# A change to a kernel

A Trainium2 kernel in Tile for eight cores. Each change is traced through the code before it is run; then its result is given, and at the end why.

## The inputs

From the reference program:

~~~python
D_MODEL = 2048
BATCH = 1
SEQ = 256
DEPTH = 1
CHUNK = 64
EPS = 1e-6
ATTN_HEADS = 16
ATTN_KV_HEADS = 2
ATTN_HEAD_DIM = 64
ATTN_GROUP = ATTN_HEADS // ATTN_KV_HEADS
ATTN_WIDTH = ATTN_HEADS * ATTN_HEAD_DIM
ATTN_KV_WIDTH = ATTN_KV_HEADS * ATTN_HEAD_DIM
WINDOW = 128
WINDOW_CHUNKS = WINDOW // CHUNK
HG_WIDTH = D_MODEL - ATTN_WIDTH
HG_EXPAND = 128
HG_HEADS = HG_WIDTH // HG_EXPAND
HG_KEY_DIM = HG_EXPAND
HG_VAL_DIM = HG_WIDTH // HG_HEADS
HG_KEY_WIDTH = HG_HEADS * HG_KEY_DIM
D_MIX = ATTN_WIDTH + HG_WIDTH
D_FF = 5632
CONV_WIDTH = 3
SPLIT_SIZES = (ATTN_WIDTH, ATTN_KV_WIDTH, ATTN_KV_WIDTH, HG_KEY_WIDTH, HG_KEY_WIDTH, HG_WIDTH, HG_WIDTH)
SPLIT_POINTS = tuple(int(s) for s in np.cumsum(SPLIT_SIZES)[:-1])
D_IN_PROJ = int(sum(SPLIT_SIZES))
kernel_name = "hybrid_swa_hgrn2_convffn"
_drawn_inputs = setup_float32
def setup_float32(seed: int = 0) -> dict:
    key = jax.random.key(0)
    ks = jax.random.split(key, 16)
    nrm = jax.random.normal
    return {
        "x": nrm(ks[0], (BATCH, SEQ, D_MODEL), jnp.float32),
        "attn_norm": 1.0 + 0.02 * nrm(ks[1], (DEPTH, D_MODEL), jnp.float32),
        "w_in": nrm(ks[2], (DEPTH, D_MODEL, D_IN_PROJ), jnp.float32) * D_MODEL ** -0.5,
        "q_norm": 1.0 + 0.02 * nrm(ks[3], (DEPTH, ATTN_HEAD_DIM), jnp.float32),
        "k_norm": 1.0 + 0.02 * nrm(ks[4], (DEPTH, ATTN_HEAD_DIM), jnp.float32),
        "attn_sinks": 0.5 * nrm(ks[5], (DEPTH, ATTN_HEADS), jnp.float32),
        "hg_lb_logits": 0.5 * nrm(ks[6], (DEPTH + 1, HG_KEY_WIDTH), jnp.float32),
        "hg_norm": 1.0 + 0.02 * nrm(ks[7], (DEPTH, HG_VAL_DIM), jnp.float32),
        "w_out": nrm(ks[8], (DEPTH, D_MIX, D_MODEL), jnp.float32) * D_MIX ** -0.5,
        "ffn_norm": 1.0 + 0.02 * nrm(ks[9], (DEPTH, D_MODEL), jnp.float32),
        "w_ffn_up": nrm(ks[10], (DEPTH, D_MODEL, 2 * D_FF), jnp.float32) * D_MODEL ** -0.5,
        "ffn_conv_w": nrm(ks[11], (DEPTH, CONV_WIDTH, 2 * D_FF), jnp.float32) * CONV_WIDTH ** -0.5,
        "ffn_conv_b": 0.01 * nrm(ks[12], (DEPTH, 2 * D_FF), jnp.float32),
        "w_ffn_down": nrm(ks[13], (DEPTH, D_FF, D_MODEL), jnp.float32) * D_FF ** -0.5,
    }
def setup_float32(seed=0):
    import zlib
    import numpy as np
    out = dict(_drawn_inputs(seed))
    spreads = {}
    factors = {'attn_norm': 3.967,
     'q_norm': 8.0,
     'k_norm': 8.0,
     'attn_sinks': 8.0,
     'hg_norm': 6.236,
     'ffn_norm': 11.593,
     'ffn_conv_b': 24.499}
    for name, (base, spread) in spreads.items():
        noise = np.random.default_rng([zlib.crc32(name.encode()), seed]).standard_normal(out[name].shape)
        drawn = base * np.exp(spread * noise) if base else spread * noise
        out[name] = __import__('jax').numpy.asarray(drawn.astype(out[name].dtype))
    for name, factor in factors.items():
        out[name] = (out[name] * factor).astype(out[name].dtype)
    return out
def setup_inputs():
    return {k: jnp.asarray(v).astype(jnp.bfloat16) for k, v in setup_float32(0).items()}
~~~

## The kernel

This version passes the check below. Parts that the changes do not touch are left out, as marked.

~~~python
import numpy as np
import ml_dtypes
from concourse import mybir
import concourse.bass as bass
from concourse.replica_groups import get_dma_mask_from_physical, logical_to_physical_core_id
BF = mybir.dt.bfloat16
F32 = mybir.dt.float32
ACT = mybir.ActivationFunctionType
ALU = mybir.AluOpType
AX = mybir.AxisListType
ENG = mybir.EngineType
ALL = ("core_a", "core_b", "hbm")
COLS = ("hbm", "core_a", "core_b")
GROUPS = [list(range(8))]
EPS = 1e-6
LEVELS = [64, 32, 16, 8, 4]
def input_shard_spec():
    return {
# ... lines 19 to 23 left out
        "ffn_norm": (None, COLS),
# ... lines 25 to 29 left out
def _masks():
# ... lines 31 to 33 left out
    for i, L in enumerate(LEVELS):
        same = (s // (2 * L)) == (t // (2 * L))
# ... lines 36 to 38 left out
def _dist():
# ... lines 40 to 42 left out
    for blk, (toff, soff) in enumerate([(0, 0), (128, 0), (128, 128)]):
# ... lines 44 to 47 left out
        d[:, blk, :] = np.where(ok, np.abs(tt - ss), BIG)
    return d
def kernel(tc, ins, outs):
    nc = tc.nc
    V, S, G, T, Q = nc.vector, nc.scalar, nc.gpsimd, nc.tensor, nc.sync
    out = outs[0][0]
    cb_np = np.concatenate([np.eye(128, dtype=np.float32), _masks().reshape(128, -1), _dist().reshape(128, -1)], 1)
    cb_d = nc.inline_tensor(cb_np.astype(ml_dtypes.bfloat16), name="constb")
    heads = np.arange(16).reshape(8, 1, 2)
    sl_np = np.broadcast_to(-(2.0 ** (-8.0 * (heads + 1) / 16.0)), (8, 128, 2)).astype(np.float32)
    sl_d = nc.inline_tensor(np.ascontiguousarray(sl_np), name="slopes")
    gpid = G.partition_id()
    with tc.sbuf_pool(name="sb", bufs=1) as sb, tc.psum_pool(name="ps", bufs=8) as ps:
        early = tc.sbuf_pool(name="early", bufs=1)
        ep = early.__enter__()
        def tile(shape, dt, name, pool=None):
            return (pool or ep).tile(shape, dt, name=name)
        def bank(shape=(128, 512), dt=F32):
            return ps.tile(list(shape), dt, name="bank", tag="bank")
# ... lines 67 to 80 stand in the diff
            nsem[0] += 1
            return cc.sems[nsem[0] - 1]
        def send(dst, src):
            sem = next_sem()
            inc = cc.remote_dma_broadcast_einops(dst[:], src[:], remote_sem=sem, repeat="R p f -> S p R f")
            cc.wait_inc(sem, inc, acquire=[dst[:]])
        def swap(dst, src):
            sem = next_sem()
            for arm in tc.SwitchCoreId([ENG.Pool], n=128):
                me = arm.logical % 8
                peer = logical_to_physical_core_id(arm.logical - me + (me ^ 1))
                mask = get_dma_mask_from_physical(int(arm), peer)
                assert bin(mask).count("1") == 16
                cc.remote_dma(dst[:], src[:], remote_sem=sem, pid=peer % 8, routing_id=arm.pa.rid, dma_engine_mask=mask)
            cc.wait_inc(sem, 16, acquire=[dst[:]])
        def after(load, gate):
            tc.add_manual_dep(load.ins, gate.ins.name,
                              mybir.DependencyInfo(mybir.DependencyClass.Sync, mybir.DependencyReason.DATA), reason="load order")
        pa = tc.sbuf_pool(name="pa", bufs=1)
        pp = pa.__enter__()
        x_sb = tile([128, 2, 1024], BF, "x_sb", pp)
        xr = ins["x"][0].rearrange("(a p) c -> p a c", p=128)
        cb = tile([128, 1280], BF, "cb")
        an = tile([128, 8], BF, "an")
        Q.dma_start(out=x_sb[:, 0, :], in_=xr[:, 0, :])
        S.dma_start(out=x_sb[:, 1, :], in_=xr[:, 1, :])
        S.dma_start(out=cb[:, 0:128], in_=cb_d[:, 0:128])
        S.dma_start(out=an[:], in_=ins["attn_norm"][0].rearrange("(p t) -> p t", p=128))
        S.preload_act_table_set("natural_log_exp_and_others")
        pid = Q.partition_id()
        kvh = pid // 4
        ident = cb[:, 0:128]
        wi = ins["w_in"][0].rearrange("(p t) c -> p t c", p=128)
        pair = pid // 2
        wring = [tile([128, 8, 256], BF, f"wring{i}", pp) for i in range(3)]
        w_kv = tile([128, 8, 2, 64], BF, "w_kv", pp)
        def load_w(slot, off, t0=0, t1=8):
            return Q.dma_start(out=wring[slot][:, t0:t1], in_=wi[:, t0:t1, bass.ds(pair * 256 + off, 256)])
# ... lines 119 to 125 stand in the diff
        gq = tile([128, 64], BF, "gq")
        gk = tile([128, 64], BF, "gk")
        sink = tile([128, 2], BF, "sink")
        nsl = tile([128, 2], F32, "nsl")
        fn = tile([128, 2], BF, "fn", sb)
        with nc.allow_non_contiguous_dma(reason="small vectors"):
            G.dma_start(out=nsl[:], in_=sl_d[bass.ds(gpid, 1), :, :].rearrange("o p h -> (o p) h"))
            G.dma_start(out=lb2[:], in_=ins["hg_lb_logits"][:, :].rearrange("l p -> p l"))
# ... lines 134 to 142 stand in the diff
        NA, NB = 384, 320
        wupA = [tile([128, 8, 2, NA], BF, f"wupA{j}", sb) for j in range(2)]
        wupB = [tile([128, 8, 2, NB], BF, f"wupB{j}", sb) for j in range(2)]
# ... lines 146 to 152 stand in the diff
            if part == 0:
                return Q.dma_start(out=wupA[j][:, ss, ab, :], in_=wu[:, ss, j, ab, bass.ds(pid * 704, NA)])
            return Q.dma_start(out=wupB[j][:, ss, ab, :], in_=wu[:, ss, j, ab, bass.ds(pid * 704 + NA, NB)])
        def load_down(part):
            if part < 4:
                ss = slice(part * 2, part * 2 + 2)
                return Q.dma_start(out=wdA[:, ss], in_=wd[0:384].rearrange("(p i) s c -> p s i c", i=3)[:, ss])
# ... lines 160 to 166 stand in the diff
        def load_conv():
# ... lines 168 to 180 stand in the diff
        V.memset(warm[:], 0.0)
        ones = tile([128, 256], F32, "ones", sb)
        V.memset(ones[:], 1.0)
        onesb = tile([128, 128], BF, "onesb")
        V.memset(onesb[:], 1.0 / 128.0)
        lnx = tile([128, 2], F32, "lnx")
        ssx = tile([128, 2], F32, "ssx")
        identf = tile([128, 128], F32, "identf", sb)
        vown = V.partition_id() % 2
        voth = 1 - vown
        V.tensor_copy(out=identf[:], in_=ident)
        def spin(n):
            pw = bank()
            for _ in range(n):
                T.matmul(pw[:, 0:256], warm[:, 0:128], warm[:], start=True, stop=True)
        spin(15)
        E = tile([128, 8, 256], F32, "E")
# ... lines 198 to 204 stand in the diff
            pt = bank((128, 2, 256), BF)
            for a in range(2):
                for tt in range(2):
                    T.transpose(pt[:, tt, a * 128:(a + 1) * 128], x_sb[:, a, q * 2 + tt::8], ident)
            V.tensor_tensor(xT[:, q * 2:q * 2 + 2, :], pt[:], an[:, q * 2:q * 2 + 2].unsqueeze(2).to_broadcast([128, 2, 256]),
                            ALU.mult)
        def fmul(out_, a, b, e=V):
            e.tensor_tensor(out_, a, b, ALU.mult)
        def proj(slot, between=None):
            p = bank()
            for t in range(8):
                for blk in range(2):
                    mm = T.matmul(p[:, blk * 256:(blk + 1) * 256], wring[slot][:, t, blk * 128:(blk + 1) * 128], xT[:, t, :],
                                  start=(t == 0 and blk == 0), stop=(t == 7), skip_group_check=True)
                if between and t == 3:
                    between()
            return p, mm
        def tok_proj(w, n, between=None):
            p = bank()
            for a in range(2):
                if between and a == 1:
                    between()
                for t in range(8):
                    mm = T.matmul(p[:, a * n:(a + 1) * n], xT[:, t, a * 128:(a + 1) * 128], w(t),
                                  start=(a == 0 and t == 0), stop=(t == 7), skip_group_check=True)
            return p, mm
        s_ = {n: tile([128, 256], F32, "s_" + n, pp) for n in ("f", "kv", "q", "hq")}
        s_["i"], s_["g"] = s_["f"], s_["kv"]
        def evac_cols(n, p):
            return S.copy(s_[n][:], p[:, bass.ds(soth * 256, 256)])
        def evac_tok(n, p):
            for a in range(2):
                src = p[:, a * 128:(a + 1) * 128] if n == "kv" else p[:, bass.ds(soth * 128 + a * 256, 128)]
                e_ = S.activation(s_[n][:, a * 128:(a + 1) * 128], src, ACT.Copy, scale=rstd[:, a:a + 1])
            return e_
# ... lines 240 to 276 stand in the diff
        S.activation(lbe[:], lbd[:], ACT.Exp)
        ln1l = tile([128, 1], F32, "ln1l")
        S.activation(ln1l[:], lbe[:], ACT.Ln, bias=1.0)
# ... lines 280 to 294 stand in the diff
        S.activation(ef[:], zf[:], ACT.Exp, scale=-1.0)
        l1f = tile([128, 256], F32, "l1f")
# ... lines 297 to 320 stand in the diff
            for a in range(2):
# ... lines 322 to 338 stand in the diff
            cv = cn[:].rearrange("p (n l) -> p n l", l=2 * L)
            dv = D[:, i, :].rearrange("p (n l) -> p n l", l=2 * L)
            ref = bv[:, :, L - 1:L].to_broadcast([128, 128 // L, L])
# ... lines 342 to 348 stand in the diff
        def xlevel(i, L, e):
            xv = X[:, i, :].rearrange("p (n l) -> p n l", l=2 * L)
# ... lines 351 to 442 stand in the diff
        for a in range(2):
            sl = slice(a * 128, (a + 1) * 128)
            pA, pB = bank(), bank()
            pAB.append((pA, pB))
            for i in range(6):
                dst = pA[:, i * 128:(i + 1) * 128] if i < 4 else pB[:, (i - 4) * 128:(i - 3) * 128]
                if i < 5:
                    T.matmul(dst, X[:, i + 1, sl], X[:, i + 1, sl], start=True, stop=True)
                else:
                    T.matmul(dst, X[:, 7, sl], X[:, 6, sl], start=True, stop=True)
            if a == 0:
                T.matmul(pB[:, 256:384], X[:, 0, 0:128], X[:, 0, 128:256], start=True, stop=True)
        def lmask(a):
# ... lines 456 to 470 stand in the diff
        gz = tile([128, 256], F32, "gz", m2)
        PT = tile([128, 6, 128], BF, "PT", m2)
        ptp = bank((128, 6, 128), BF)
# ... lines 474 to 485 stand in the diff
        s2o = tile([128, 256], BF, "s2o", m2)
        mixA = tile([128, 256], BF, "mixA", m2)
        va = [iv[:, a, 128:256] for a in range(2)]
        poa = [bank(), bank()]
        for h in range(2):
            T.matmul(poa[h][:, 0:128], va[0], PT[:, h * 3, :], start=True, stop=True)
            T.matmul(poa[h][:, 128:256], va[0], PT[:, h * 3 + 1, :], start=True, stop=False)
            T.matmul(poa[h][:, 128:256], va[1], PT[:, h * 3 + 2, :], start=False, stop=True)
        T.matmul(po_h[:, 128:256], iv[:, 0, 0:128], PC[:], start=True, stop=False)
        for i in range(6):
            T.matmul(po_h[:, 128:256], iv[:, 1, 0:128], PL[1][:, i, :], start=False, stop=(i == 5))
        pso = bank()
        g_mixA = S.copy(mixA[0:64, :], poa[0][0:64, 0:256])
        V.tensor_copy(out=mixA[64:128, :], in_=poa[1][64:128, 0:256])
# ... lines 500 to 506 stand in the diff
        S.activation(lo_[:], lo_[:], ACT.Exp, scale=-0.5)
        mixH = tile([128, 256], BF, "mixH", m2)
        g_mix = V.tensor_tensor(mixH[:], gz[:], lo_[:], ALU.mult)
        send(mH, mixH)
        after(load_up(0, 1, 0, 1), g_mix)
        load_up(0, 1, 1, 0)
        px = [bank(), bank()]
        for j in range(2):
            for a in range(2):
                T.matmul(px[j][:, a * 128:(a + 1) * 128], xo[:, a, j::2], ident, start=(a == 0), stop=False)
# ... lines 517 to 523 stand in the diff
        pst = bank()
        for j in range(2):
            for r in range(8):
                T.matmul(px[j][:, 0:256], wo[:, 8 + r, j::2], mH[:, r, :], start=False, stop=(r == 7))
            V.tensor_scalar(x2g[j][:, 0:256], px[j][:, 0:256], fnf[:, j:j + 1], None, ALU.mult)
            S.activation(s2x[:, j, :], px[j][:, 0:256], ACT.Square)
            if j == 0:
                send(h2[0], x2g[0])
        spin(5)
        for a in range(2):
            for j in range(2):
                T.matmul(pst[:, a:a + 1], s2x[:, j, a * 128:(a + 1) * 128], onesb[:, 0:1], start=(j == 0), stop=(j == 1))
        V.tensor_copy(out=x2g[1][:, 256:258], in_=pst[:, 0:2])
# ... lines 537 to 542 stand in the diff
        for ab in range(2):
            for sh in range(2):
                load_up(1, 0, ab, sh)
        for j in range(2):
            S.copy(x2f[:, j, :], px[j][:, 0:256])
        pu = [bank() for _ in range(6)]
        def up_half(i, j, first, last):
            for s in range(8):
                q = _col_block(s)
                if i < 5:
                    for ab in range(2):
                        w = wupA[j][:, q, ab, i:384:3] if i < 3 else wupB[j][:, q, ab, i - 3:256:2]
                        mm = T.matmul(pu[i][:, ab * 256:(ab + 1) * 256], w, h2[j][:, s, 0:256],
                                      start=(first and s == 0 and ab == 0), stop=(last and s == 7), skip_group_check=True)
                else:
                    mm = T.matmul(pu[i][:, 0:256], wum[j][:, q].rearrange("p b c -> p (b c)"), h2[j][:, s, 0:256],
                                  start=(first and s == 0), stop=(last and s == 7))
            return mm
        r2B = tile([128, 256], F32, "r2B", sb)
        def r2_bcast():
            st2 = tile([128, 4], F32, "st2", m2)
            V.tensor_reduce(st2[:], h2[1][:, :, 256:260].rearrange("p r a -> p a r"), AX.X, ALU.add)
            st = tile([128, 2], F32, "st", m2)
            V.tensor_tensor(st[:], st2[:, 0:2], st2[:, 2:4], ALU.add)
            S.activation(st[:], st[:], ACT.Ln, scale=1.0 / 16.0, bias=EPS)
            r2 = tile([128, 2], F32, "r2", m2)
            S.activation(r2[:], st[:], ACT.Exp, scale=-0.5)
            S.preload_act_table_set("silu_and_others")
            diag2 = tile([128, 2, 128], F32, "diag2", m2)
            for a in range(2):
                V.tensor_scalar(diag2[:, a, :], identf[:], r2[:, a:a + 1], None, ALU.mult)
            r2_ps = bank()
            for a in range(2):
                T.matmul(r2_ps[:, a * 128:(a + 1) * 128], ones[:, 0:128], diag2[:, a, :], start=True, stop=True)
# ... lines 577 to 579 left out
        for ab in range(2):
            for sh in range(2):
                load_up(1, 1, ab, sh)
        r2_bcast()
        mm = up_half(0, 1, False, True)
        cwAf = tile([128, 4, 2, 3], F32, "cwAf", sb)
        V.tensor_copy(out=cwAf[:], in_=cwA[:])
        cwBf = tile([128, 4, 2, 2], F32, "cwBf", sb)
        V.tensor_copy(out=cwBf[:], in_=cwB[:])
        cwmf = tile([128, 4], F32, "cwmf", sb)
        V.tensor_copy(out=cwmf[:], in_=cwm[:])
# ... lines 591 to 596 left out
        G.memset(uss[:, :, :, 0:2], 0.0)
        def wc(i, k, ab):
            if i < 3:
                return cwAf[:, k, ab, i:i + 1]
            return cwBf[:, k, ab, i - 3:i - 2] if i < 5 else cwmf[:, k:k + 1]
        cs = {}
        def scale_tap(i):
            nab = 2 if i < 5 else 1
            V.tensor_tensor(uss[:, i, 0:nab, 2:258], pu[i][:, 0:nab * 256].rearrange("p (b t) -> p b t", b=nab),
                            r2B[:].unsqueeze(1).to_broadcast([128, nab, 256]), ALU.mult)
            c = cs[i] = tile([128, nab, 256], F32, f"c{i}", fp)
            for ab in range(nab):
                S.activation(c[:, ab, :], uss[:, i, ab, 2:258], ACT.Identity, scale=wc(i, 2, ab), bias=wc(i, 3, ab))
        def taps(i):
            nab = 2 if i < 5 else 1
            c = cs[i]
            for ab in range(nab):
                for k in (1, 0):
                    V.scalar_tensor_tensor(c[:, ab, :], uss[:, i, ab, k:k + 256], wc(i, k, ab), c[:, ab, :], ALU.mult, ALU.add)
            np_ = 128 if i < 5 else 64
            si = tile([np_, 256], F32, f"si{i}", fp)
            S.activation(si[:], c[0:np_, 0, :], ACT.Silu)
            return si
        def gate(i, si):
            c = cs[i]
            if i < 5:
                other = c[:, 1, :]
            else:
                bm = tile([64, 256], F32, "bm", fp)
                V.tensor_copy(out=bm[:], in_=c[64:128, 0, :])
# ... lines 627 to 633 stand in the diff
                up_half(i, 0, True, False)
            if i >= 1:
                mm = up_half(i, 1, False, True)
            if i < 4:
                after(load_down(i * 2), mm)
                load_down(i * 2 + 1)
            if i == 1:
                for j in range(2):
                    G.tensor_copy(out=wum[j][:], in_=wupB[j][:, :, :, 256:320])
            if i == 2:
                x2t = tile([128, 2, 256], F32, "x2t", sb)
                x2t_ps = bank()
                for a in range(2):
                    for j in range(2):
                        T.transpose(x2t_ps[:, a * 256 + j * 128:a * 256 + (j + 1) * 128], x2f[:, j, a * 128:(a + 1) * 128], identf[:])
                S.copy(x2t[:].rearrange("p a (q j) -> p a j q", j=2),
                       x2t_ps[:].rearrange("p (a j q) -> p a j q", a=2, j=2))
            if si is not None:
                gate(i - 1, si)
            scale_tap(i)
            si = taps(i)
        gate(5, si)
        py = [bank() for _ in range(2)]
        def down(a, tiles):
# ... lines 658 to 665 stand in the diff
            for arm in tc.SwitchCoreId([ENG.Pool], n=128):
                me = arm.logical % 8
                core = [logical_to_physical_core_id(arm.logical - me + r_) for r_ in range(8)]
                if me == 0:
                    inc = sum(bin(get_dma_mask_from_physical(core[r_], core[0])).count("1") for r_ in range(1, 8))
                    cc.wait_inc(sem, inc, acquire=[yg[a][:]])
                else:
                    cc.remote_dma(yg[a][:, me, :], yg[a][:, 0, :], remote_sem=sem, pid=core[0] % 8, routing_id=arm.pa.rid,
                                  dma_engine_mask=get_dma_mask_from_physical(int(arm), core[0]))
            for hb in range(2):
                Q.dma_start(out=out[a * 128:(a + 1) * 128, hb * 1024:(hb + 1) * 1024].rearrange("p (m c) -> p m c", m=4),
                            in_=yg[a][:, hb::2, :])
        down(0, range(0, 4))
        down(1, range(0, 3))
        down(0, range(4, 6))
        collect(0)
# ... lines 682 to 684 left out
        coll.__exit__(None, None, None)
        order.__exit__(None, None, None)
~~~

## The check

Each version is built for the chip and then run in the instruction-level simulator with its race detector on. The run must end, and the outputs must be finite and agree with the reference within bounds. A version can fail by a data race, a semaphore race, a deadlock, NaN or inf, wrong values, a read of memory that it has not written, or a refusal by the build. The simulator fills memory that was never written with NaN and refuses most reads of bytes that still belong to an earlier tile. Tile gives a tile its slot at its first write; tiles of one tag take their slots in the order in which the code first writes them, while other ready work may be reordered; a deadlock over slots is found when the kernel is built.

## Change 1, to the kernel above

~~~diff
--- before.py
+++ after.py
@@ -67,14 +67,14 @@
         mA = tile([128, 8, 256], BF, "mA", sb)
         mH = tile([128, 8, 256], BF, "mH", sb)
         h2 = [tile([128, 8, 256], BF, "h20", sb), tile([128, 8, 260], BF, "h21", sb)]
-        acts = [tile([128, 8, 256], BF, f"act{i}", sb) for i in range(5)] + [tile([64, 8, 256], BF, "actm", sb)]
+        acts = [tile([128, 8, 256], BF, f"act{i}", sb) for i in range(5)] + [tile([128, 8, 256], BF, "actm", sb)]
         yg = [tile([128, 8, 256], BF, f"yg{a}", sb) for a in range(2)]
         rst = tile([128, 2], F32, "rst")
         rcv = {n: tile([128, 256], F32, "r_" + n) for n in ("f", "hq", "kv", "q", "i", "g")}
         recv_bufs = [rst, *rcv.values(), mA, mH, *h2, *acts, *yg]
         order = tc.manual_schedule(engines={ENG.PE, ENG.Activation, ENG.DVE, ENG.SP, ENG.Pool})
         order.__enter__()
-        coll = tc.collective(replica_groups=GROUPS, shared_outs=[t_[:] for t_ in recv_bufs], sems=len(recv_bufs))
+        coll = tc.collective(replica_groups=GROUPS, shared_outs=[t_[:] for t_ in recv_bufs], sems=len(recv_bufs) + 1)
         cc = coll.__enter__()
         nsem = [0]
         def next_sem():
@@ -119,7 +119,7 @@
         load_w(0, 2304)
         Q.dma_start(out=w_kv[:, :, 0, :], in_=wi[:, :, bass.ds(kvh * 64 + 1024, 64)])
         Q.dma_start(out=w_kv[:, :, 1, :], in_=wi[:, :, bass.ds(kvh * 64 + 1152, 64)])
-        load_w(1, 0)
+        q_load = load_w(1, 0)
         Q.dma_start(out=cb[:, 896:1280], in_=cb_d[:, 896:1280])
         lb2 = tile([128, 2], BF, "lb2")
         hgn = tile([128, 1], BF, "hgn")
@@ -134,9 +134,6 @@
             Q.dma_start(out=gq[:], in_=ins["q_norm"][:, :].to_broadcast([128, 64]))
             Q.dma_start(out=gk[:], in_=ins["k_norm"][:, :].to_broadcast([128, 64]))
             Q.dma_start(out=sink[:], in_=ins["attn_sinks"][:, :].to_broadcast([128, 2]))
-            Q.dma_start(out=hgn[:], in_=ins["hg_norm"][0].rearrange("(p o) -> p o", o=1))
-            Q.dma_start(out=fn[:], in_=ins["ffn_norm"][0].rearrange("(p j) -> p j", p=128))
-        load_w(2, 1280, 0, 4)
         wo = tile([128, 16, 256], BF, "wo", sb)
         xo = tile([128, 2, 256], BF, "xo")
         wor = ins["w_out"][0].rearrange("(t p) c -> p t c", p=128)
@@ -146,7 +143,7 @@
         wu = ins["w_ffn_up"][0].rearrange("(s p j) (ab c) -> p s j ab c", p=128, j=2, ab=2)
         wdA = tile([128, 8, 3, 256], BF, "wdA", sb)
         wdB = tile([128, 8, 2, 256], BF, "wdB", sb)
-        wdm = tile([64, 8, 256], BF, "wdm", sb)
+        wdm = tile([128, 4, 256], BF, "wdm", sb)
         wd = ins["w_ffn_down"][0].rearrange("(s q) c -> q s c", s=8)
         def load_up(part, j, ab, sh):
             ss = slice(sh * 4, sh * 4 + 4)
@@ -160,7 +157,9 @@
             if part < 7:
                 ss = [slice(0, 3), slice(3, 6), slice(6, 8)][part - 4]
                 return Q.dma_start(out=wdB[:, ss], in_=wd[384:640].rearrange("(p i) s c -> p s i c", i=2)[:, ss])
-            return Q.dma_start(out=wdm[:], in_=wd[640:704])
+            for par in range(2):
+                ld = Q.dma_start(out=wdm[par * 64:par * 64 + 64], in_=wd[640:704, par::2])
+            return ld
         cwA = tile([128, 4, 2, 3], BF, "cwA", sb)
         cwB = tile([128, 4, 2, 2], BF, "cwB", sb)
         cwm = tile([128, 4], BF, "cwm", sb)
@@ -168,13 +167,17 @@
             with nc.allow_non_contiguous_dma(reason="small vectors"):
                 cwr = ins["ffn_conv_w"][0].rearrange("k (ab c) -> k ab c", ab=2)
                 cbr = ins["ffn_conv_b"][0].rearrange("(ab c) -> ab c", ab=2)
+                G.dma_start(out=cwA[:, 0:3], in_=cwr[:, :, bass.ds(gpid * 704, 384)].rearrange("k ab (p i) -> p k ab i", p=128))
+                G.dma_start(out=cwA[:, 3, :, :], in_=cbr[:, bass.ds(gpid * 704, 384)].rearrange("ab (p i) -> p ab i", p=128))
+                G.dma_start(out=cwB[:, 0:3], in_=cwr[:, :, bass.ds(gpid * 704 + 384, 256)].rearrange("k ab (p i) -> p k ab i", p=128))
+                G.dma_start(out=cwB[:, 3, :, :], in_=cbr[:, bass.ds(gpid * 704 + 384, 256)].rearrange("ab (p i) -> p ab i", p=128))
+        def load_conv_m():
+            with nc.allow_non_contiguous_dma(reason="small vectors"):
+                cwr = ins["ffn_conv_w"][0].rearrange("k (ab c) -> k ab c", ab=2)
+                cbr = ins["ffn_conv_b"][0].rearrange("(ab c) -> ab c", ab=2)
                 for ab in range(2):
-                    Q.dma_start(out=cwA[:, 0:3, ab, :], in_=cwr[:, ab, bass.ds(pid * 704, 384)].rearrange("k (p i) -> p k i", p=128))
-                    Q.dma_start(out=cwB[:, 0:3, ab, :], in_=cwr[:, ab, bass.ds(pid * 704 + 384, 256)].rearrange("k (p i) -> p k i", p=128))
-                    Q.dma_start(out=cwm[ab * 64:ab * 64 + 64, 0:3], in_=cwr[:, ab, bass.ds(pid * 704 + 640, 64)].rearrange("k p -> p k"))
-                    Q.dma_start(out=cwm[ab * 64:ab * 64 + 64, 3:4], in_=cbr[ab, bass.ds(pid * 704 + 640, 64)].rearrange("(p o) -> p o", o=1))
-                Q.dma_start(out=cwA[:, 3, :, :], in_=cbr[:, bass.ds(pid * 704, 384)].rearrange("ab (p i) -> p ab i", p=128))
-                Q.dma_start(out=cwB[:, 3, :, :], in_=cbr[:, bass.ds(pid * 704 + 384, 256)].rearrange("ab (p i) -> p ab i", p=128))
+                    G.dma_start(out=cwm[ab * 64:ab * 64 + 64, 0:3], in_=cwr[:, ab, bass.ds(gpid * 704 + 640, 64)].rearrange("k p -> p k"))
+                    G.dma_start(out=cwm[ab * 64:ab * 64 + 64, 3:4], in_=cbr[ab, bass.ds(gpid * 704 + 640, 64)].rearrange("(p o) -> p o", o=1))
         masks = cb[:, 128:896].rearrange("p (l t) -> p l t", l=6)
         dist = cb[:, 896:1280]
         warm = tile([128, 256], BF, "warm", sb)
@@ -198,7 +201,8 @@
         junk = E[:].rearrange("p a c -> p (a c)")
         xT = tile([128, 8, 256], BF, "xT")
         for a in range(2):
-            S.activation(junk[:, a * 1024:(a + 1) * 1024], x_sb[:, a, :], ACT.Square, accum_out=ssx[:, a:a + 1])
+            g_ss = S.activation(junk[:, a * 1024:(a + 1) * 1024], x_sb[:, a, :], ACT.Square, accum_out=ssx[:, a:a + 1])
+        after(q_load, g_ss)
         swap(rst, ssx)
         soth = 1 - S.partition_id() % 2
         for q in range(4):
@@ -240,37 +244,33 @@
         def swp(n):
             swap(rcv[n], s_[n])
         p_f, g_f = proj(0)
-        after(load_w(2, 1280, 4, 8), g_f)
-        load_w(0, 3328, 0, 4)
+        after(load_w(2, 1280, 0, 4), g_f)
+        load_w(2, 1280, 4, 8)
+        Q.dma_start(out=hgn[:], in_=ins["hg_norm"][0].rearrange("(p o) -> p o", o=1))
+        Q.dma_start(out=fn[:], in_=ins["ffn_norm"][0].rearrange("(p j) -> p j", p=128))
         rstd = tile([128, 2], F32, "rstd")
         diag = tile([128, 2, 128], F32, "diag")
         rB_ps = bank()
         p_kv, _ = tok_proj(lambda t: w_kv[:, t].rearrange("p a c -> p (a c)"), 128)
-        evac_cols("f", p_f)
-        swp("f")
         V.tensor_tensor(ssx[:], ssx[:], rst[:], ALU.add)
         S.activation(lnx[:], ssx[:], ACT.Ln, scale=1.0 / 2048, bias=EPS)
         S.activation(rstd[:], lnx[:], ACT.Exp, scale=-0.5)
         for a in range(2):
             V.tensor_scalar(diag[:, a, :], identf[:], rstd[:, a:a + 1], None, ALU.mult)
-        def rB_mm():
-            for a in range(2):
-                T.matmul(rB_ps[:, a * 128:(a + 1) * 128], ones[:, 0:128], diag[:, a, :], start=True, stop=True)
-        p_q, g_q = tok_proj(lambda t: wring[1][:, t, :], 256, rB_mm)
+        for a in range(2):
+            T.matmul(rB_ps[:, a * 128:(a + 1) * 128], ones[:, 0:128], diag[:, a, :], start=True, stop=True)
+        evac_cols("f", p_f)
+        swp("f")
+        p_q, g_q = tok_proj(lambda t: wring[1][:, t, :], 256)
         g_skv = evac_tok("kv", p_kv)
-        after(load_w(0, 3328, 4, 8), g_skv)
         swp("kv")
+        after(load_w(0, 3328, 0, 4), g_skv)
+        load_w(0, 3328, 4, 8)
+        p_hq, _ = proj(2)
         def zadd(n, p):
             z = tile([128, 256], F32, "z" + n)
             V.tensor_tensor(z[:], p[:, bass.ds(vown * 256, 256)], rcv[n][:], ALU.add)
             return z
-        qkv = tile([128, 2, 4, 64], F32, "qkv")
-        def tok_sum(n, p, g0):
-            for a in range(2):
-                src = p[:, bass.ds(vown * 128 + a * 256, 128)]
-                V.scalar_tensor_tensor(qkv[:, a, g0:g0 + 2, :], src.rearrange("p (g d) -> p g d", g=2), rstd[:, a:a + 1],
-                                       rcv[n][:, a * 128:(a + 1) * 128].rearrange("p (g d) -> p g d", g=2), ALU.mult, ALU.add)
-        p_hq, _ = proj(2)
         lbd = tile([128, 1], F32, "lbd")
         V.tensor_tensor(lbd[:], lb2[:, 1:2], lb2[:, 0:1], ALU.subtract)
         lbe = tile([128, 1], F32, "lbe")
@@ -280,15 +280,6 @@
         lb = tile([128, 1], F32, "lb")
         S.activation(lb[:], ln1l[:], ACT.Exp, scale=-1.0)
         zf = zadd("f", p_f)
-        hgf = tile([128, 1], F32, "hgf")
-        V.tensor_copy(out=hgf[:], in_=hgn[:])
-        fnf = tile([128, 2], F32, "fnf")
-        V.tensor_copy(out=fnf[:], in_=fn[:])
-        nsink = tile([128, 2], F32, "nsink")
-        V.tensor_scalar(nsink[:], sink[:], -1.0, None, ALU.mult)
-        Sc = tile([128, 2, 386], F32, "Sc")
-        for c in (128, 385):
-            V.tensor_copy(out=Sc[:, :, c:c + 1], in_=nsink[:].unsqueeze(2))
         fmul(zf[:], zf[:], rB_ps[:, 0:256])
         V.tensor_scalar(zf[:], zf[:], -20.0, None, ALU.max)
         ef = tile([128, 256], F32, "ef")
@@ -297,24 +288,26 @@
         S.activation(l1f[:], ef[:], ACT.Ln, bias=1.0)
         lf = tile([128, 256], F32, "lf")
         S.activation(lf[:], ef[:], ACT.Ln, scale=lb[:], bias=1.0)
+        rB = tile([128, 256], F32, "rB")
+        S.copy(rB[:], rB_ps[:, 0:256])
         gkk = tile([128, 64], F32, "gkk")
         V.scalar_tensor_tensor(gkk[:], gq[:], 0.125, gk[:], ALU.mult, ALU.mult)
-        rB = tile([128, 256], F32, "rB")
-        S.copy(rB[:], rB_ps[:, 0:256])
         lnoml = tile([128, 1], F32, "lnoml")
         V.tensor_tensor(lnoml[:], lbd[:], ln1l[:], ALU.subtract)
-        for a in range(2):
-            g_sq = V.tensor_scalar(s_["q"][:, a * 128:(a + 1) * 128], p_q[:, bass.ds(voth * 128 + a * 256, 128)], rstd[:, a:a + 1],
-                                   None, ALU.mult)
-        kg = tile([128, 2, 64], F32, "kg")
-        G.tensor_tensor(qkv[:, :, 0:2, :], s_["kv"][:].rearrange("p (a g d) -> p a g d", a=2, g=2),
-                        rcv["kv"][:].rearrange("p (a g d) -> p a g d", a=2, g=2), ALU.add)
-        swp("q")
-        after(load_w(1, 4352, 0, 4), g_sq)
+        nsink = tile([128, 2], F32, "nsink")
+        V.tensor_scalar(nsink[:], sink[:], -1.0, None, ALU.mult)
         Bh = tile([128, 2, 384], F32, "Bh")
         for h in range(2):
             V.tensor_scalar(Bh[:, h, :], dist, nsl[:, h:h + 1], None, ALU.mult)
+        qkv = tile([128, 2, 4, 64], F32, "qkv")
+        G.tensor_tensor(qkv[:, :, 0:2, :], s_["kv"][:].rearrange("p (a g d) -> p a g d", a=2, g=2),
+                        rcv["kv"][:].rearrange("p (a g d) -> p a g d", a=2, g=2), ALU.add)
+        for a in range(2):
+            g_sq = V.tensor_scalar(s_["q"][:, a * 128:(a + 1) * 128], p_q[:, bass.ds(voth * 128 + a * 256, 128)], rstd[:, a:a + 1],
+                                   None, ALU.mult)
         G.tensor_tensor(zf[:], zf[:], l1f[:], ALU.add)
+        swp("q")
+        after(load_w(1, 4352, 0, 4), g_sq)
         fac = tile([128, 2, 3], F32, "fac")
         sqk_t = tile([128, 2, 192], F32, "sqk", pp)
         def sumsq(g0, g1):
@@ -322,17 +315,12 @@
                 for g_ in range(g0, g1):
                     S.activation(sqk_t[:, a, g_ * 64:(g_ + 1) * 64], qkv[:, a, (0, 2, 3)[g_], :], ACT.Square,
                                  accum_out=fac[:, a, g_:g_ + 1])
+        sumsq(0, 1)
         V.tensor_tensor(lf[:], lf[:], l1f[:], ALU.subtract)
         b = tile([128, 256], F32, "b")
         V.tensor_tensor_scan(b[:], ones[:], lf[:], 0.0, ALU.mult, ALU.add)
-        g_shq = evac_cols("hq", p_hq)
-        swp("hq")
-        sumsq(0, 1)
-        fmul(kg[:], qkv[:, :, 0, :], gkk[:].unsqueeze(1).to_broadcast([128, 2, 64]), G)
-        after(load_w(1, 4352, 4, 8), g_shq)
         cn = tile([128, 256], F32, "cn")
         V.scalar_tensor_tensor(cn[:], zf[:], lnoml[:], b[:], ALU.subtract, ALU.add)
-        iv = tile([128, 2, 256], BF, "iv")
         D = E
         def dlevel(i, L, e):
             bv = b[:].rearrange("p (n l) -> p n l", l=2 * L)
@@ -342,7 +330,6 @@
             e.tensor_tensor(dv[:, :, L:2 * L], bv[:, :, L:2 * L], ref, ALU.subtract)
             e.tensor_tensor(dv[:, :, 0:L], ref, cv[:, :, 0:L], ALU.subtract)
         LV = [128] + LEVELS
-        p_i, g_i = tok_proj(lambda t: wring[0][:, t, :], 256)
         X = tile([128, 8, 256], BF, "X")
         def xexp(i):
             S.activation(X[:, i, :], D[:, i, :], ACT.Exp)
@@ -351,92 +338,129 @@
             qv_ = qh[:].rearrange("p (n l) -> p n l", l=2 * L)
             fmul(xv[:, :, L:2 * L], xv[:, :, L:2 * L], qv_[:, :, L:2 * L], e)
         dlevel(1, LV[1], G)
-        dlevel(3, LV[3], G)
-        tok_sum("q", p_q, 2)
+        g_shq = evac_cols("hq", p_hq)
+        swp("hq")
+        after(load_w(1, 4352, 4, 8), g_shq)
+        kg = tile([128, 2, 64], F32, "kg")
+        fmul(kg[:], qkv[:, :, 0, :], gkk[:].unsqueeze(1).to_broadcast([128, 2, 64]), G)
+        for i in (3, 5, 2):
+            dlevel(i, LV[i], G)
+        for a in range(2):
+            V.scalar_tensor_tensor(qkv[:, a, 2:4, :], p_q[:, bass.ds(vown * 128 + a * 256, 128)].rearrange("p (g d) -> p g d", g=2),
+                                   rstd[:, a:a + 1], rcv["q"][:, a * 128:(a + 1) * 128].rearrange("p (g d) -> p g d", g=2),
+                                   ALU.mult, ALU.add)
         sumsq(1, 3)
-        dlevel(0, LV[0], V)
         S.activation(fac[:], fac[:], ACT.Ln, scale=1.0 / 64, bias=EPS)
         S.activation(fac[:], fac[:], ACT.Exp, scale=-0.5)
-        zq = zadd("hq", p_hq)
-        fmul(zq[:], zq[:], rB[:])
+        dlevel(0, LV[0], V)
+        dlevel(4, LV[4], V)
         qt = tile([128, 2, 2, 64], F32, "qt")
         kt = tile([128, 2, 2, 64], F32, "kt")
         V.tensor_tensor(qt[:], qkv[:, :, 2:4, :], fac[:, :, 1:3].unsqueeze(3).to_broadcast([128, 2, 2, 64]), ALU.mult)
         for a in range(2):
             V.tensor_scalar(kt[:, a], kg[:, a].unsqueeze(1).to_broadcast([128, 2, 64]), fac[:, a, 0:1], None, ALU.mult)
+        zq = zadd("hq", p_hq)
+        fmul(zq[:], zq[:], rB[:])
         V.tensor_scalar(zq[:], zq[:], -40.0, None, ALU.max)
-        dlevel(5, LV[5], G)
-        dlevel(2, LV[2], G)
+        bv4 = b[:].rearrange("p (n l) -> p n l", l=4)
+        mid4 = bv4[:, :, 1:2].to_broadcast([128, 64, 4])
+        V.tensor_tensor(D[:, 6, :].rearrange("p (n l) -> p n l", l=4), bv4, mid4, ALU.subtract)
+        V.tensor_tensor(D[:, 7, :].rearrange("p (n l) -> p n l", l=4), mid4, cn[:].rearrange("p (n l) -> p n l", l=4), ALU.subtract)
+        p_i, g_i = tok_proj(lambda t: wring[0][:, t, :], 256)
+        xexp(1)
+        xexp(0)
         g_si = evac_tok("i", p_i)
         swp("i")
+        iv = tile([128, 2, 256], BF, "iv")
         for hh in range(2):
             G.tensor_copy(out=iv[:, :, 128 + hh * 64:192 + hh * 64], in_=qkv[:, :, 1, :])
-        for i in (1, 0, 3):
-            xexp(i)
-        p_g, g_g = proj(1)
         qkT_ps = bank()
         for a in range(2):
             T.transpose(qkT_ps[:, a * 128:(a + 1) * 128], qt[:, a].rearrange("p h d -> p (h d)"), identf[:])
             T.transpose(qkT_ps[:, 256 + a * 128:256 + (a + 1) * 128], kt[:, a].rearrange("p h d -> p (h d)"), identf[:])
         qkT = tile([128, 512], F32, "qkT")
         eq = tile([128, 256], F32, "eq")
+        S.copy(qkT[:], qkT_ps[:])
         S.activation(eq[:], zq[:], ACT.Exp, scale=-1.0)
-        g_sg = evac_cols("g", p_g)
-        swp("g")
+        xexp(3)
         S.activation(eq[:], eq[:], ACT.Ln, bias=1.0)
-        S.copy(qkT[:], qkT_ps[:])
+        xexp(5)
         S.activation(eq[:], eq[:], ACT.Exp, scale=-1.0)
-        dlevel(4, LV[4], V)
-        bv4 = b[:].rearrange("p (n l) -> p n l", l=4)
-        mid4 = bv4[:, :, 1:2].to_broadcast([128, 64, 4])
-        V.tensor_tensor(D[:, 6, :].rearrange("p (n l) -> p n l", l=4), bv4, mid4, ALU.subtract)
-        V.tensor_tensor(D[:, 7, :].rearrange("p (n l) -> p n l", l=4), mid4, cn[:].rearrange("p (n l) -> p n l", l=4), ALU.subtract)
-        qh = tile([128, 256], BF, "qh")
-        for i in (5, 2, 4, 7, 6):
-            xexp(i)
+        xexp(2)
+        xexp(4)
+        p_sc = []
+        def scores():
+            for h in range(2):
+                hp = slice(h * 64, h * 64 + 64)
+                p = bank()
+                p_sc.append(p)
+                for blk, (ta, sa) in enumerate([(0, 0), (1, 0), (1, 1)]):
+                    T.matmul(p[:, blk * 128:(blk + 1) * 128], qkT[hp, ta * 128:(ta + 1) * 128],
+                             qkT[hp, 256 + sa * 128:256 + (sa + 1) * 128], start=True, stop=True)
+        p_g, g_g = proj(1, scores)
         Q.dma_start(out=cb[:, 128:896], in_=cb_d[:, 128:896])
         Q.dma_start(out=xo[:], in_=xr[:, :, bass.ds(pair * 256, 256)])
         Q.dma_start(out=wo[:, 0:4], in_=wor[:, 0:4])
-        load_conv()
         after(Q.dma_start(out=wo[:, 4:8], in_=wor[:, 4:8]), g_si)
         for wq in (2, 3):
             Q.dma_start(out=wo[:, wq * 4:wq * 4 + 4], in_=wor[:, wq * 4:wq * 4 + 4])
+        Sc = tile([128, 2, 386], F32, "Sc")
+        nm4 = tile([128, 2, 2], F32, "nm4")
+        qh = tile([128, 256], BF, "qh")
+        for a in range(2):
+            V.scalar_tensor_tensor(iv[:, a, 0:128], p_i[:, bass.ds(vown * 128 + a * 256, 128)], rstd[:, a:a + 1],
+                                   rcv["i"][:, a * 128:(a + 1) * 128], ALU.mult, ALU.add)
+        for c in (128, 385):
+            V.tensor_copy(out=Sc[:, :, c:c + 1], in_=nsink[:].unsqueeze(2))
+        for h in range(2):
+            for a, (lo, hi) in enumerate([(0, 128), (128, 384)]):
+                V.tensor_tensor_reduce(out=Sc[:, h, lo + a:hi + a], in0=p_sc[h][:, lo:hi], in1=Bh[:, h, lo:hi], scale=-1.0,
+                                       scalar=nsink[:, h:h + 1], op0=ALU.add, op1=ALU.min, accum_out=nm4[:, h, a:a + 1])
+            if h == 0:
+                fmul(qh[:], zq[:], eq[:])
+        g_sg = V.tensor_copy(out=s_["g"][:], in_=p_g[:, bass.ds(voth * 256, 256)])
         after(load_up(0, 0, 0, 0), g_sg)
         for ab, sh in ((0, 1), (1, 0), (1, 1)):
             load_up(0, 0, ab, sh)
         load_up(0, 1, 0, 0)
+        for i in (1, 3, 5):
+            xlevel(i, LV[i], G)
+        swp("g")
         pa.__exit__(None, None, None)
         m2pool = tc.sbuf_pool(name="m2", bufs=1, reuse_waits="tile")
         m2 = m2pool.__enter__()
-        for a in range(2):
-            V.scalar_tensor_tensor(iv[:, a, 0:128], p_i[:, bass.ds(vown * 128 + a * 256, 128)], rstd[:, a:a + 1],
-                                   rcv["i"][:, a * 128:(a + 1) * 128], ALU.mult, ALU.add)
-        nm4 = tile([128, 2, 2], F32, "nm4")
-        for h in range(2):
-            hp = slice(h * 64, h * 64 + 64)
-            p = bank()
-            for blk, (ta, sa) in enumerate([(0, 0), (1, 0), (1, 1)]):
-                T.matmul(p[:, blk * 128:(blk + 1) * 128], qkT[hp, ta * 128:(ta + 1) * 128],
-                         qkT[hp, 256 + sa * 128:256 + (sa + 1) * 128], start=True, stop=True)
-            for a, (lo, hi) in enumerate([(0, 128), (128, 384)]):
-                V.tensor_tensor_reduce(out=Sc[:, h, lo + a:hi + a], in0=p[:, lo:hi], in1=Bh[:, h, lo:hi], scale=-1.0,
-                                       scalar=nsink[:, h:h + 1], op0=ALU.add, op1=ALU.min, accum_out=nm4[:, h, a:a + 1])
-            if h == 0 and a == 1:
-                fmul(qh[:], zq[:], eq[:])
         P = tile([128, 2, 386], BF, "P", m2)
         den = tile([128, 2, 2], F32, "den")
+        rden = tile([128, 2, 2], F32, "rden")
+        Pn = tile([128, 2, 384], BF, "Pn", m2)
         def softmax(h):
             for a, (lo, hi) in enumerate([(0, 129), (129, 386)]):
                 S.activation(P[:, h, lo:hi], Sc[:, h, lo:hi], ACT.Exp, scale=-1.0, bias=nm4[:, h, a:a + 1],
                              accum_out=den[:, h, a:a + 1])
+        def normalize(h):
+            V.reciprocal(rden[:, h], den[:, h])
+            for a, (lo, hi) in enumerate([(0, 128), (128, 384)]):
+                if h == 0:
+                    V.tensor_scalar(Pn[:, h, lo:hi], P[:, h, lo + a:hi + a], rden[:, h, a:a + 1], None, ALU.mult)
+                else:
+                    S.activation(Pn[:, h, lo:hi], P[:, h, lo + a:hi + a], ACT.Copy, scale=rden[:, h, a:a + 1])
         softmax(0)
+        xexp(7)
+        xexp(6)
         softmax(1)
-        for i in (0, 1, 2, 3, 4, 5):
-            xlevel(i, LV[i], G if i in (1, 3, 5) else V)
+        for i in (0, 2, 4):
+            xlevel(i, LV[i], V)
+        hgf = tile([128, 1], F32, "hgf")
+        V.tensor_copy(out=hgf[:], in_=hgn[:])
+        fnf = tile([128, 2], F32, "fnf")
+        V.tensor_copy(out=fnf[:], in_=fn[:])
+        normalize(0)
         fmul(X[:, 6, :], X[:, 6, :], qh[:])
         zg = zadd("g", p_g)
         fmul(zg[:], zg[:], rB[:], G)
         G.tensor_scalar(zg[:], zg[:], -40.0, None, ALU.max)
+        load_conv()
+        normalize(1)
         PL = [tile([128, 6, 128], BF, f"PL{a}", m2) for a in range(2)]
         PC = tile([128, 128], BF, "PC", m2)
         pAB = []
@@ -456,15 +480,6 @@
             pA, pB = pAB[a]
             fmul(PL[a][:, 0:4, :], pA[:].rearrange("p (l t) -> p l t", l=4), masks[:, 0:4, :])
             fmul(PL[a][:, 4:6, :], pB[:, 0:256].rearrange("p (l t) -> p l t", l=2), masks[:, 4:6, :])
-        rden = tile([128, 2, 2], F32, "rden")
-        Pn = tile([128, 2, 384], BF, "Pn", m2)
-        for h in range(2):
-            V.reciprocal(rden[:, h], den[:, h])
-            for a, (lo, hi) in enumerate([(0, 128), (128, 384)]):
-                if h == 0:
-                    V.tensor_scalar(Pn[:, h, lo:hi], P[:, h, lo + a:hi + a], rden[:, h, a:a + 1], None, ALU.mult)
-                else:
-                    S.activation(Pn[:, h, lo:hi], P[:, h, lo + a:hi + a], ACT.Copy, scale=rden[:, h, a:a + 1])
         lmask(0)
         lmask(1)
         eg = tile([128, 256], F32, "eg", m2)
@@ -474,12 +489,12 @@
         for h in range(2):
             for blk in range(3):
                 T.transpose(ptp[:, h * 3 + blk, :], Pn[:, h, blk * 128:(blk + 1) * 128], ident)
+        S.copy(PC[:], pAB[0][1][:, 256:384])
+        S.activation(eg[:], zg[:], ACT.Exp, scale=-1.0)
         S.copy(PT[:], ptp[:])
-        S.copy(PC[:], pAB[0][1][:, 256:384])
         po_h = bank()
         for i in range(6):
             T.matmul(po_h[:, 0:128], iv[:, 0, 0:128], PL[0][:, i, :], start=(i == 0), stop=(i == 5))
-        S.activation(eg[:], zg[:], ACT.Exp, scale=-1.0)
         S.activation(eg[:], eg[:], ACT.Ln, bias=1.0)
         S.activation(eg[:], eg[:], ACT.Exp, scale=-1.0)
         fmul(gz[:], zg[:], eg[:], G)
@@ -500,7 +515,7 @@
         send(mA, mixA)
         S.activation(s2o[:], po_h[:, 0:256], ACT.Square)
         T.matmul(pso[:, 0:256], onesb[:], s2o[:], start=True, stop=True)
-        spin(7)
+        spin(3)
         lo_ = tile([128, 256], F32, "lo_", m2)
         S.activation(lo_[:], pso[:, 0:256], ACT.Ln, bias=EPS)
         V.scalar_tensor_tensor(gz[:], gz[:], hgf[:], po_h[:, 0:256], ALU.mult, ALU.mult)
@@ -517,7 +532,6 @@
         for j in range(2):
             for r in range(8):
                 T.matmul(px[j][:, 0:256], wo[:, r, j::2], mA[:, r, :], start=False, stop=False)
-        spin(2)
         x2f = tile([128, 2, 256], F32, "x2f", sb)
         x2g = [tile([128, 256], BF, "x2g0", m2), tile([128, 260], BF, "x2g1", m2)]
         s2x = tile([128, 2, 256], BF, "s2x", m2)
@@ -537,6 +551,7 @@
         g_x2 = V.tensor_tensor(x2g[1][:, 258:260], pst[:, 0:2], x2g[1][:, 256:258], ALU.subtract)
         send(h2[1], x2g[1])
         spin(4)
+        load_conv_m()
         for a in range(2):
             G.memset(yg[a][:], 0.0)
         after(load_up(0, 1, 1, 1), g_x2)
@@ -627,7 +642,11 @@
                 other = bm[:]
             ac = tile([128 if i < 5 else 64, 256], BF, f"ac{i}", fp)
             fmul(ac[:], si[:], other)
-            send(acts[i], ac)
+            if i < 5:
+                send(acts[i], ac)
+            else:
+                for par in range(2):
+                    send(acts[i][par * 64:par * 64 + 64], ac)
         si = None
         for i in range(6):
             if i >= 2:
@@ -658,8 +677,9 @@
             sl = slice(a * 128, (a + 1) * 128)
             for i in tiles:
                 for s in range(8):
-                    rhs = wdA[:, s, i, :] if i < 3 else (wdB[:, s, i - 3, :] if i < 5 else wdm[:, s, :])
-                    T.matmul(py[a][:, 0:256], acts[i][:, s, sl], rhs, start=(i == 0 and s == 0), stop=(i == 5 and s == 7))
+                    hp = slice(0, 128) if i < 5 else slice(s % 2 * 64, s % 2 * 64 + 64)
+                    rhs = wdA[:, s, i, :] if i < 3 else (wdB[:, s, i - 3, :] if i < 5 else wdm[hp, s // 2, :])
+                    T.matmul(py[a][:, 0:256], acts[i][hp, s, sl], rhs, start=(i == 0 and s == 0), stop=(i == 5 and s == 7))
         def collect(a):
             V.tensor_tensor(yg[a][:, 0, :], py[a][:, 0:256], x2t[:, a, :], ALU.add)
             sem = next_sem()
~~~

### Trace

1. Hunks in order.
- `actm` goes from 64 to 128 partitions, and the semaphore count gains one.
- `q_load` is named. The `hgn`, `fn` and first `load_w(2, ...)` loads leave their place.
- `wdm` becomes `[128, 4, 256]`, filled by two DMAs over the parity of s.
- The conv loads move to the Pool queue with `gpid`, and `cwm` moves into `load_conv_m`.
- `after(q_load, g_ss)` is added.
- The projection and gate section is reordered (`rB_ps`, `p_hq`, `dlevel`, `xexp`). Scores move inside `proj(1, scores)`, and `s_["g"]` is evacuated by VectorE.
- `normalize` is placed earlier and `load_conv` later, and spins shrink.
- The act 5 send becomes two half sends. `down` uses `hp` for i = 5.

2. Semaphores. `recv_bufs` holds 1 + 6 + 2 + 2 + 6 + 2 = 19, so 20 are reserved. Uses: swaps rst, f, kv, q, hq, i, g = 7; mA, mH and two h2 = 4; acts 5 + 2 = 7; collect 2. The total is 20, and the last call returns `cc.sems[19]`. Each wait has its own semaphore.

3. Can `after(q_load, g_ss)` close a cycle? The SP queue holds q_load, and everything behind it, until the second Square activation. That activation reads `x_sb[:, 1]`, loaded on the ScalarE queue; the first Square reads `x_sb[:, 0]`, loaded on SP before q_load. Neither printed Square needs an SP load behind q_load. The gate is traced after the load it gates, unlike the other gates, but the graph has no cycle. Lines 183 to 197 as printed only use `ident`, which ScalarE's queue loads.

4. `hgn` and `fn` now load outside `allow_non_contiguous_dma`. `fn` is `(p j) -> p j`, inner step 1 with two elements, the form of `an`, which also loads outside. `hgn` has an inner dimension of one element with step 1. Whether a builder check objects to that is not on the page; the inner step is not strided. Both are read later, by `hgf` and `fnf`, which now follow the loads.

5. Pool conv loads. `cwA[:, 0:3]` is [128, 3, 2, 3]; the source `k ab (p i) -> p k ab i` is the same shape with i contiguous. `cwB` gives [128, 3, 2, 2]. `gpid` is the Pool register already used for `nsl`. `cwm` gets columns 0:3 and 3:4 on both 64-partition halves before `cwmf` copies it. Every byte is covered.

6. PSUM slots under tag `bank`, first writes in order: pw, pt0 to pt3, p_f, p_kv, rB_ps fill eight. Then p_q, p_hq, p_i, qkT_ps and p_g can follow the releases of pw and pt0 to pt3. p_sc[0] and p_sc[1] come next, wanting p_f and p_kv back. Readers of p_f are `evac_cols("f")` and `zadd("f", p_f)`; p_kv is read by `evac_tok`; both precede in program order. rB_ps ends at `S.copy(rB[:], ...)`. The four pA/pB banks follow the last reads of rB_ps, p_q, p_hq and p_i or qkT_ps. No release lies behind its waiter.

7. Scores inside p_g. At t = 3 six matmuls with `start=True` go to two other banks, then p_g resumes at t = 4 without `start`. The Trainium skill's PSUM page says that `first_mm` clears bits only in its own 2 KiB bank, so p_g keeps its sum. h = 0 reads partitions 0 to 63 and h = 1 reads 64 to 127, each into its own `bank()`.

8. Definitions before reads. `dlevel` runs for 1, 3, 5, 2 on Pool and 0, 4 on VectorE, all after `cn`. D[6] and D[7] are written before `xexp(7)` and `xexp(6)`. `xlevel` 1, 3, 5 on Pool follow `qh`, written between the two score reductions; 0, 2, 4 follow on VectorE. `rB` is copied before `zq` uses it. `gkk` precedes `kg`, `nsink` precedes `Sc`. `zadd("g")` needs rcv["g"], and `swp("g")` is earlier. `s_["g"]` shares bytes with `s_["kv"]`, whose Pool add was traced earlier. `pa` is left only after `proj(1)` and `swp("g")`.

9. Values of the mid tile. `load_down(7)` puts s = par + 2k at `wdm[par*64 : par*64+64, k]`. For s = 0 the operand is `wdm[0:64, 0]`; for s = 3 it is `wdm[64:128, 1]`; for s = 7, `wdm[64:128, 3]`. `acts[5]` gets `ac` in both halves from all eight cores, each with its own wait. The contraction pairs equal partitions, and 0 and 64 are legal starts. Arithmetic and initialisation hold.

10. How do those eight matmuls meet in PSUM? The line is
`T.matmul(py[a][:, 0:256], acts[i][hp, s, sl], rhs, ...)`.
At s = 0 the rows are 0 to 63, so the row tile starts at 0. At s = 1 they are 64 to 127, so it starts at 64. Both write `py[a][:, 0:256]`: the same bank, all four quadrants, the same 256 columns. Then s = 2 is back at row 0, up to s = 7 at row 64. Before the change all eight used rows 0 to 63 and shared a row tile.

11. Does anything order s = 0 against s = 1? Both are TensorE instructions, and no wait or other engine stands between them. The Trainium skill's PSUM page states that different row tiles cannot access one PSUM bank at the same time, that software must synchronise them, and that two such writes of one tiling mode into one bank and quadrant raise PSUM_COLLISION at four or more fp32 columns. The tensor engine page has matmuls in distinct row groups start about 4 ns apart and run concurrently. Here 256 columns stream, so the pair overlaps. Queue order does not close this; step 7's scores avoid it by separate banks, while `py[a]` is one bank for both halves.

12. It recurs: s = 0/1 through 6/7 for a = 0 in `down(0, range(4, 6))`, and likewise wherever tile 5 runs for a = 1, whose call is not printed. Full 128-row matmuls of i = 4 share rows with both tiles and do not add to it.

13. Weighing. Slots, semaphores, the forward gate and the reordered reads all hold on the printed lines. The finding is the alternating row tiles accumulating into one bank, unordered on every schedule. The forecast is a PSUM bank conflict, counted as a data race. The doubt is whether the simulator models concurrency between row tiles; if it does not, the sums would be right.

Verdict before the run: it fails with a data race (chance of passing: 42 in 100).

### Result

The version failed with a data race.

~~~text
concourse.bass_interp.WorkerRaceCondition: Worker process crashed during simulation: 1 (exit code 1), 4 (exit code 1), 5 (exit code 1), 8 (exit code 1)
Worker 1 raised bass_rust.PsumBankConflict: PSUM bank conflict (core 0): PE WRITE(bank_1927) and the earlier PE WRITE(bank_1927) both use PSUM bank 0, partitions 0-31, and nothing orders them: the earlier instruction is PE instruction #936 and engine PE is only synchronized with PE instructions through #806. PSUM collision: two Tensor Engine matmuls from different row tiles (stationary operands at SBUF partitions 0 and 64, tiling mode 64x128) write the same PSUM bank quadrant (partitions 0-127 and 0-127) without ordering. The PE array runs different row tiles of one tiling mode concurrently; o [cut]
Prior Instruction I-1993 :  PE Matmult wait:S[DMAHW1_88]>=112 out=[dt.float32@bank_1927_set:[[512, 128], [1, 256]]] in=[dt.bfloat16@wdm_171_set:[[1024, 64], [1, 256]], dt.bfloat16@actm_114_set:[[2048, 64], [1, 128]]] start_tensor_calc=False stop_tensor_calc=False tile_size=(64, 128) tile_position=(0, 0) ldweights=False  layer=timed_kernel
Current Instruction I-1994 :  PE Matmult wait:S[DMAHW2_88]>=112 out=[dt.float32@bank_1927_set:[[512, 128], [1, 256]]] in=[dt.bfloat16@wdm_171_set+65536:[[1024, 64], [1, 256]], dt.bfloat16@actm_114_set+131328:[[2048, 64], [1, 128]]] start_tensor_calc=False stop_tensor_calc=False tile_size=(64, 128) tile_position=(64, 0) ldweights=False  layer=timed_kernel
Prior Instruction Traceback:
File "kernel.py", line 700, in kernel
down(0, range(4, 6))
File "kernel.py", line 682, in down
T.matmul(py[a][:, 0:256], acts[i][hp, s, sl], rhs, start=(i == 0 and s == 0), stop=(i == 5 and s == 7))
~~~

## Trying a fix

Steps 10 and 11 found it: I-1993 (`wdm` at partition 0, `tile_position=(0, 0)`) and I-1994 (`tile_position=(64, 0)`) both write `bank_1927` from `down(0, range(4, 6))`. The odd `s` of tile 5 need their own bank per `a`, summed in `collect`.

~~~diff
--- before.py
+++ after.py
@@ -674,4 +674,5 @@
         gate(5, si)
         py = [bank() for _ in range(2)]
+        pyo = [bank() for _ in range(2)]
         def down(a, tiles):
             sl = slice(a * 128, (a + 1) * 128)
@@ -680,6 +681,9 @@
                     hp = slice(0, 128) if i < 5 else slice(s % 2 * 64, s % 2 * 64 + 64)
                     rhs = wdA[:, s, i, :] if i < 3 else (wdB[:, s, i - 3, :] if i < 5 else wdm[hp, s // 2, :])
-                    T.matmul(py[a][:, 0:256], acts[i][hp, s, sl], rhs, start=(i == 0 and s == 0), stop=(i == 5 and s == 7))
+                    dst = pyo[a] if i == 5 and s % 2 == 1 else py[a]
+                    T.matmul(dst[:, 0:256], acts[i][hp, s, sl], rhs, start=((i == 0 and s == 0) or (i == 5 and s == 1)),
+                             stop=(i == 5 and s >= 6))
         def collect(a):
+            V.tensor_tensor(x2t[:, a, :], pyo[a][:, 0:256], x2t[:, a, :], ALU.add)
             V.tensor_tensor(yg[a][:, 0, :], py[a][:, 0:256], x2t[:, a, :], ALU.add)
             sem = next_sem()
~~~

Row tile 64 now writes only `pyo[a]` and row tile 0 only `py[a]`, so no bank meets both. Four output banks are live once the six `pu` banks have been read, within eight slots. Each VectorE add takes one PSUM input, and the partial sum stays in fp32 `x2t`. The remaining risk is a second fault that the first one hid in the half sends of `acts[5]` or in the left-out lines, and it looks small. Chance of passing: 85 in 100.

The patched version passed the check.

The run confirms that separate banks for even and odd `s` end the conflict and that values still agree; it was not run on a chip. The patch cures the fault. The half sends and the overlap of row tiles stay; it costs two more banks and one VectorE add per `a`. "Row tile 64 now writes only `pyo[a]`" and "row tile 0 only `py[a]`" hold inside `down`; `scores` uses both row tiles on its own two banks. For a = 1, the call of `down` that runs tile 5 and fills `pyo[1]` is on left-out lines, so only the passing run speaks for that half.

## Why change 1 failed

The rule is in the message and on the Trainium skill's PSUM page: different row tiles of one tiling mode run concurrently, and two of them may not write one bank quadrant unordered. In the kernel that passed before, `wdm` and `actm` had 64 partitions, so all eight matmuls of tile 5 shared one row tile and queue order was enough.

A chip would be harmed: the PSUM page measured error 1004 for such pairs at four or more fp32 columns, and these write 256.

The trace in hindsight. The forecast was right, and steps 10 and 11 decided it. The named pair is s = 0/1 of a = 0, as step 12 listed first. Recounted and holding: 19 buffers and 20 semaphores in step 2, the `wdm` indexing in step 9, and eight first-written banks in step 6. One phrase of step 11 is too wide: it says that no wait stands between the two matmuls, while the message shows I-1994 waiting for a DMA count. That wait does not order it after I-1993, so the conclusion of step 11 stands. Step 12 rested on a left-out call for a = 1 and said so. The result settles step 13's doubt: the race detector does count different row tiles of one tiling mode as concurrent. It also settles step 4's, since the build accepted the `hgn` load outside `allow_non_contiguous_dma`. No deadlock was found and PE reached tile 5, as step 3 expected. The patched version passed, which bears out the values of step 9.

To carry over. When a change splits a contraction into half-partition matmuls, check the start partition of each operand against its output bank: matmuls from different row tiles of one tiling mode must not write one bank quadrant without ordering, whether they accumulate or not.
